# A change to a kernel

A Trainium2 kernel in raw Bass. Each change is traced through the code before it is run; then its result is given, and at the end why.

## The inputs

From the reference program:

~~~python
D_MODEL = 1024
BATCH = 1
SEQ = 256
DEPTH = 2
DEC_BATCH = 8
DEC_SEQ = 4
PAST_LEN = 1024
PAGE_SIZE = 128
HEAD_DIM = 64
MIX_W = D_MODEL
CONV_CH = MIX_W // 4
CONV_WIDTH = 31
ATTN_GROUPS = ((128, 1), (512, 4), (2048, 16))
HEADS_PER_GROUP = (MIX_W - CONV_CH) // 2 // HEAD_DIM // len(ATTN_GROUPS)
ATTN_HEADS = HEADS_PER_GROUP * len(ATTN_GROUPS)
ATTN_W = ATTN_HEADS * HEAD_DIM
ATTN_SCALE = HEAD_DIM ** -0.5
RWKV_HEADS = (MIX_W - CONV_CH - ATTN_W) // HEAD_DIM
RWKV_W = RWKV_HEADS * HEAD_DIM
LORA_DECAY = 64
LORA_AAA = 64
LORA_GATE = 128
LNX_EPS = 64e-5
ROPE_THETA = 10000.0
MEM_TOKENS = 256
XATTN_HEADS = 4
XATTN_HEAD_DIM = D_MODEL // XATTN_HEADS
D_FF = 2816
NORM_EPS = 1e-6
A_COLS = 2 * CONV_CH
B_COLS = 3 * ATTN_W
C_COLS = 3 * RWKV_W + LORA_DECAY + LORA_AAA + LORA_GATE
IN_COLS = A_COLS + B_COLS + C_COLS
F32 = jnp.float32
kernel_name = 'hymba_conv_dilated_rwkv7_macaron_step'
~~~

The reference program's inputs, by name, type and shape:

~~~text
x_prompt: float32 [1, 256, 1024]
x_sample: float32 [8, 4, 1024]
cache_conv: float32 [2, 8, 30, 256]
cache_win1_k: float32 [2, 8, 128, 2, 64]
cache_win1_v: float32 [2, 8, 128, 2, 64]
cache_win2_k: float32 [2, 8, 512, 2, 64]
cache_win2_v: float32 [2, 8, 512, 2, 64]
cache_win3_k: float32 [2, 8, 1024, 2, 64]
cache_win3_v: float32 [2, 8, 1024, 2, 64]
state_shift: float32 [2, 8, 1408]
state_wkv: float32 [2, 8, 6, 64, 64]
cache_mem_k: float32 [2, 8, 256, 4, 256]
cache_mem_v: float32 [2, 8, 256, 4, 256]
mem_prompt: float32 [1, 256, 1024]
ffn1_norm: float32 [2, 1024]
ffn1_w_gate: float32 [2, 1024, 2816]
ffn1_w_up: float32 [2, 1024, 2816]
ffn1_w_down: float32 [2, 2816, 1024]
mix_norm: float32 [2, 1024]
w_in: float32 [2, 1024, 3072]
w_out: float32 [2, 1024, 1024]
conv_w: float32 [2, 31, 256]
conv_b: float32 [2, 256]
conv_ln_g: float32 [2, 256]
conv_ln_b: float32 [2, 256]
rwkv_shift_mix: float32 [2, 1408]
rwkv_w0: float32 [2, 384]
rwkv_w_up: float32 [2, 64, 384]
rwkv_a0: float32 [2, 384]
rwkv_a_up: float32 [2, 64, 384]
rwkv_g_up: float32 [2, 128, 384]
rwkv_k_k: float32 [2, 384]
rwkv_k_a: float32 [2, 384]
rwkv_r_k: float32 [2, 6, 64]
rwkv_lnx_g: float32 [2, 384]
rwkv_lnx_b: float32 [2, 384]
xattn_norm: float32 [2, 1024]
mem_norm: float32 [2, 1024]
xattn_w_q: float32 [2, 1024, 1024]
xattn_w_kv: float32 [2, 1024, 2048]
xattn_w_o: float32 [2, 1024, 1024]
ffn2_norm: float32 [2, 1024]
ffn2_w_gate: float32 [2, 1024, 2816]
ffn2_w_up: float32 [2, 1024, 2816]
ffn2_w_down: float32 [2, 2816, 1024]
final_norm: float32 [1024]
~~~

## The kernel

This version passes the check below. Parts that the changes do not touch are left out, as marked.

~~~python
from contextlib import ExitStack
import numpy as np
import concourse.bass as bass
from concourse import mybir
F32 = mybir.dt.float32
F32R = mybir.dt.float32r
ALU = mybir.AluOpType
ACT = mybir.ActivationFunctionType
AX_X = mybir.AxisListType.X
P = 128
DEPTH, D_MODEL, D_FF = 2, 1024, 2816
TP, DEC_BATCH, DEC_SEQ = 256, 8, 4
TS = DEC_BATCH * DEC_SEQ
T = TP + TS
PAST_LEN = 1024
MEM = 256
KT = D_MODEL // P
FT = D_FF // P
HD = 64
TAPS = 31
HIST = TAPS - 1
GROUPS = ((128, 1), (512, 4), (2048, 16))
G = len(GROUPS)
CACHED = tuple(min(w, PAST_LEN) for w, _ in GROUPS)
ATTN_SCALE, X_SCALE = HD ** -0.5, 256 ** -0.5
NORM_EPS, CONV_EPS, LNX_EPS = 1e-6, 1e-5, 64e-5
HALF_DECAY = 0.5 * float(np.exp(-0.5))
NEG = -1e30
J = 3
LEVELS = (2, 4, 8, 16, 32, 64)
CHUNKS = 7 * 32 + 8
K_BANKS = (1, 2, 3, 6, 0, 7)
V_BANKS = (6, 7, 6, 7, 0, 1, 2, 3)
IN_CUT = (18, 20)
C_LO, C_G, C_K, C_R, C_V = 0, 1, 2, 5, 8
NC_TILES = 11
IN_TILES = 24
SLAB = 2048
NSLOT = 4
MEMK_EARLY = 6
K_EARLY = 4
PRESUM = {"mix": 4, "xattn": KT - 1, "ffn2": KT - 1}
STAGES = (("ffn1", 33), ("in", 12), ("wink", 4), ("winv", 4), ("out", 4), ("q", 4), ("kv", 8),
          ("memk", 8), ("memv", 8), ("o", 4), ("ffn2", 33))
UNIT = SLAB // 2
# ... lines 46 to 51 stand in the diff
for _i in range(MEMK_EARLY):
    ORDER.remove(("memk", _i))
    ORDER.insert(ORDER.index(("kv", _i + K_EARLY // 2)) + 1, ("memk", _i))
SLAB_AT = {key: n for n, key in enumerate(ORDER)}
NSLAB = len(ORDER)
UNITS, NUNIT, UNIT_OF_SLAB = {}, 0, {}
for _n, (_name, _i) in enumerate(ORDER):
    if _name not in CACHES:
        UNITS.setdefault(_name, NUNIT)
        UNIT_OF_SLAB[_n] = NUNIT
        NUNIT += 2
def kv_unit(i):
    return UNIT_OF_SLAB[SLAB_AT["kv", i // 2]] + i % 2
SLAB_OF_UNIT = {u + half: (n, half) for n, u in UNIT_OF_SLAB.items() for half in range(2)}
RUN_ENDS = (UNITS["out"], UNITS["o"], NUNIT)
ROUNDS = NSLAB // NSLOT
REST = NSLAB - ROUNDS * NSLOT
ARENA = 23910
NSTORE = 9
PAR, NPAR = {}, 0
for _name, _n in (("ffn1", 8), ("mix", 8), ("xattn", 8), ("mem", 8), ("ffn2", 8), ("final", 8), ("conv_w", 2 * TAPS),
                  ("conv_b", 2), ("conv_g", 2), ("conv_beta", 2), ("shift", NC_TILES), ("w0", J), ("a0", J),
                  ("k_k", J), ("k_a", J), ("r_k", J), ("lnx_g", J), ("lnx_b", J), ("state_shift", NC_TILES * 8),
                  ("lora", 2 * J * P)):
    PAR[_name] = NPAR
    NPAR += _n
CON, NCON = {}, 0
for _name, _n in (("ident", P), ("ones", P), ("heads", P), ("turn", P), ("cos", T), ("sin", T), ("mask", 2 * G * TP),
                  ("mask_s", G * (P + TS)), ("level1", 2 * P), ("levels", len(LEVELS) * P), ("strict", P), ("upper", P),
                  ("s_masks", 6 * TS), ("s_batch", DEC_BATCH), ("scan", J * T)):
    CON[_name] = NCON
    NCON += _n
def constants():
# ... lines 85 to 139 left out
    def done(self, ins, name=None):
        if ins is not self.last:
            self.n += 1
            ins.then_inc(self.sem, 1)
            self.last = ins
        if name is not None:
            assert self.at.setdefault(name, self.n) == self.n, name
        return ins
# ... lines 148 to 151 left out
    def value(self, l, name):
        return l * self.total + (self.total + (self.known.get(name, 1) if self.known else 1))
# ... lines 154 to 157 left out
def program(nc, x_in, mem_in, stream, small, consts, conv_hist, wkv_in, copies, outs, known=None):
    (y_out, conv_out, kv_out, shift_out, wkv_p_out, wkv_s_out, memk_out, memv_out) = outs
    known = known or {}
    with ExitStack() as ctx:
# ... lines 162 to 165 left out
        bank = [ctx.enter_context(nc.psum_tensor(f"bank{i}", [P, 512], F32)) for i in range(8)]
# ... lines 167 to 170 left out
        h_mem = sb("h_mem", [P, 2, KT, T])
        h_at = nc.sbuf_base - 2 * KT * T * 4
        h, h_free = h_mem[:, 0], h_mem[:, 1]
        h_lo, h_hi = split_at("h_lo", [P, KT, T], h_at), split_at("h_hi", [P, KT, T], h_at + KT * T * 4)
        w_hi = ctx.enter_context(nc.sbuf_tensor("w_hi", [P, NW, UNIT], F32R))
        w_lo = ctx.enter_context(nc.sbuf_tensor("w_lo", [P, NW, UNIT], F32R))
# ... lines 177 to 290 left out
        tensor_done, vector_done, scalar_done = sem("tensor_done"), sem("vector_done"), sem("scalar_done")
# ... lines 292 to 301 left out
        TL, VL, SL, PL = (Line(s, known.get(n)) for s, n in ((tensor_done, "t"), (vector_done, "v"), (scalar_done, "s"),
                                                             (pool_done, "p")))
# ... lines 304 to 406 left out
        def next_unit(u):
            return u + NW if all(not u < end <= u + NW for end in RUN_ENDS) else None
# ... lines 409 to 419 left out
        def _(pe):
# ... lines 421 to 423 left out
            for l in range(DEPTH):
                TL.begin_layer()
                free = [None] * 8
                def claim(b, released_by):
                    if free[b] is not None:
                        pe.wait_ge(*reached(l, *free[b]))
                    free[b] = released_by
# ... lines 431 to 433 left out
                def split(u, k):
                    pe.wait_ge(vector_done, VL.value(l, ("lo", u)))
                    return tuple(w[:, u % NW, :].rearrange("p (k c) -> p k c", k=k) for w in (w_hi, w_lo))
                def mm3(out, lhs, rhs, start, stop):
                    mm(out, lhs[0], rhs[0], start=start, stop=False)
                    mm(out, lhs[0], rhs[1], start=False, stop=False)
                    return mm(out, lhs[1], rhs[0], start=False, stop=stop)
# ... lines 441 to 449 left out
                def ffn(tag):
                    sum_squares(tag)
                    for t in range(FT):
# ... lines 453 to 455 left out
                        for b, o in ((gb, 0), (ub, 1)):
                            u = UNITS[tag] + 2 * t + o
                            hi, lo_ = split(u, KT)
                            for k in range(KT):
                                if t == 0 and o == 0:
                                    pe.wait_ge(vector_done, VL.value(l, (tag, "h_lo", k)))
                                i = mm3(bank[b][:, 0:T], (hi[:, k, :], lo_[:, k, :]), (h_hi[:, k, :], h_lo[:, k, :]),
                                        k == 0, k == KT - 1)
                            TL.done(i, ("unit", u))
                            TL.done(i, (tag, "up" if o else "gate", t))
                    for q in range(2 * FT):
                        half, t = divmod(q, FT)
                        u = UNITS[tag] + 2 * FT + q // 2
                        if q % 2 == 0:
                            hi, lo_ = split(u, 2)
                        if half == 0:
                            pe.wait_ge(vector_done, VL.value(l, (tag, "hid_lo", t)))
                        for d in range(4):
# ... lines 474 to 477 left out
                            i = mm3(bank[b][:, 0:T], (hi[:, q % 2, s_], lo_[:, q % 2, s_]), (hid_hi[:, t, :], hid_lo[:, t, :]),
                                    t == 0, t == FT - 1)
                        if q % 2 == 1:
                            TL.done(i, ("unit", u))
                        if t == FT - 1:
                            TL.done(i, (tag, "down", half))
                def columns(tag, first, tiles, src, src_name, banks, reader):
                    for t in tiles:
                        b = banks[t % len(banks)]
                        claim(b, reader(t))
                        hi, lo_ = split(first + t, KT)
                        for k in range(KT):
                            if t == 0:
                                pe.wait_ge(*reached(l, *src_name(k)))
                            i = mm3(bank[b][:, 0:src[0].shape[2]], (hi[:, k, :], lo_[:, k, :]), (src[0][:, k, :], src[1][:, k, :]),
                                    k == 0, k == KT - 1)
                        TL.done(i, ("unit", first + t))
                        TL.done(i, (tag, "cols", t))
# ... lines 496 to 502 left out
                def project(tiles):
                    columns("in", UNITS["in"], tiles, (h_hi, h_lo), lambda k: (VL, ("mix", "h_lo", k)), range(7), in_reader)
# ... lines 505 to 786 left out
                def apply_probs(u):
# ... lines 788 to 796 left out
                    claim(b, (SL, ("attn", u)))
# ... lines 798 to 802 left out
                    TL.done(i, ("attn", u))
                chunk_group = (0, 1, 1, 1, 1, 2, 2)
                def cache_scores(pair):
# ... lines 806 to 808 left out
                    w = arrived(SLAB_AT["wink", pair])
# ... lines 810 to 815 left out
                    TL.done(i, ("slab", SLAB_AT["wink", pair]))
# ... lines 817 to 820 left out
                                   skip_group_check=True)
                        TL.done(i, "s_scores")
                pe.wait_ge(vector_done, VL.value(l, "roped"))
                for u in range(5):
                    if u < 4:
                        scores(u)
                        cache_scores(u)
                    if u:
                        apply_probs(u - 1)
                sum_squares("mem", MEM, hm)
                claim(3, (SL, "psT"))
                claim(4, (SL, "psn"))
                pe.wait_ge(vector_done, VL.value(l, "s_probs"))
                for g in range(G):
                    o = g * (P + TS)
                    i = nc.tensor.transpose(bank[3][:, g * 64:(g + 1) * 64], ss[0:64, o:o + P], ident[0:64, 0:64])
                TL.done(i, "psT")
                for g in range(G):
                    o = g * (P + TS)
                    i = nc.tensor.transpose(bank[4][0:TS, g * 64:(g + 1) * 64], ss[0:64, o + P:o + P + TS], ident[0:64, 0:64])
                TL.done(i, "psn")
                claim(5, (SL, "s_out"))
                pe.wait_ge(scalar_done, SL.value(l, "psn"))
                for g in range(G):
                    mm(bank[5][0:64, g * P:(g + 1) * P], psn[0:TS, g, :], vtok_s[0:TS, g, :], start=g == 0, stop=False,
                       skip_group_check=True)
                pe.wait_ge(scalar_done, SL.value(l, "psT"))
                for pair_ in range(4):
                    w = arrived(SLAB_AT["winv", pair_])
                    for ch, g in enumerate(chunk_group):
                        for e in range(2):
                            i = mm(bank[5][e * 32:(e + 1) * 32, g * P:(g + 1) * P],
                                   p_rows[:, e, pair_ * 224 + ch * 32:pair_ * 224 + (ch + 1) * 32],
# ... lines 854 to 879 stand in the diff
                    columns("k", kv_unit(tiles[0]) - tiles[0], tiles, (hm_hi, hm_lo), lambda k: (VL, ("mem", "h_lo", k)), K_BANKS,
                            lambda t: (SL, ("kx", t)))
                memory_keys((0,))
                sum_squares("xattn")
                memory_keys((1,))
                memory_keys(range(2, K_EARLY))
                columns("q", UNITS["q"], range(KT), (h_hi, h_lo), lambda k: (VL, ("xattn", "h_lo", k)), range(7), lambda t: (SL, ("qx", t)))
                def sample_scores(b_):
                    if b_ == 0:
                        pe.wait_ge(scalar_done, SL.value(l, ("qx", KT - 1)))
                        claim(4, (SL, ("xexp", 8)))
                    w = arrived(SLAB_AT["memk", b_]).rearrange("p (d m) -> p d m", d=KT)
                    for half in range(2):
                        for hd in range(4):
                            dt = 2 * hd + half
                            i = mm(bank[4][hd * 32:(hd + 1) * 32, 0:MEM], qz[:, dt, b_ * 32:(b_ + 1) * 32], w[:, dt, :],
                                   start=b_ == 0 and half == 0, stop=b_ == DEC_BATCH - 1 and half == 1, skip_group_check=True)
                    TL.done(i, ("slab", SLAB_AT["memk", b_]))
                    if b_ == DEC_BATCH - 1:
                        TL.done(i, ("xs", 8))
                for n in (2, 3):
                    memory_keys((2 * n, 2 * n + 1))
                    sample_scores(n - 2)
                pe.wait_ge(scalar_done, SL.value(l, ("kx", KT - 1)))
                for u in range(8):
                    hd, qt = divmod(u, 2)
                    if qt == 0:
                        claim(hd, (SL, ("xexp", u + 1)))
                    for dt in range(2):
                        i = mm(bank[hd][:, qt * MEM:(qt + 1) * MEM], qx[:, 2 * hd + dt, qt * P:(qt + 1) * P], kx[:, 2 * hd + dt, :],
                               start=dt == 0, stop=dt == 1)
                    TL.done(i, ("xs", u))
                for n in range(4):
                    for mt in range(2):
                        claim(V_BANKS[n * 2 + mt], (SL, ("vx", n * 2 + mt)))
                    for half in range(2):
                        u = kv_unit(KT + 2 * n + half)
                        hi, lo_ = split(u, KT // 2)
                        for mt in range(2):
                            for k4 in range(KT // 2):
                                k, s_ = half * (KT // 2) + k4, slice(mt * P, (mt + 1) * P)
                                i = mm3(bank[V_BANKS[n * 2 + mt]][:, 0:256], (hm_hi[:, k, s_], hm_lo[:, k, s_]),
                                        (hi[:, k4, :], lo_[:, k4, :]), k == 0, k == KT - 1)
                            if mt:
                                TL.done(i, ("unit", u))
# ... lines 925 to 969 left out
                columns("o", UNITS["o"], range(KT), (ox_hi, ox_lo), lambda k: (VL, "oxs_lo"),
# ... lines 971 to 978 left out
        def _(act):
# ... lines 980 to 982 left out
            for l in range(DEPTH):
                SL.begin_layer()
                def copy(out, in_, name=None):
                    return SL.done(nc.scalar.copy(out, in_), name)
                def split(u):
                    if u is None:
                        return
                    act.wait_ge(*landed(l, SLAB_OF_UNIT[u][0]))
                    if u >= NW:
                        act.wait_ge(tensor_done, TL.value(l, ("unit", u - NW)))
                    else:
                        held = max(v for v in range(NUNIT) if v % NW == u % NW)
                        act.wait_ge(tensor_done, TL.value_before(l, ("unit", held)))
                    copy(w_hi[:, u % NW, :], raw_unit(u), ("hi", u))
# ... lines 997 to 1002 left out
                def rms(tag, src, rs_, n, ready, between=lambda: None, hi=None, meanwhile=lambda k: None):
# ... lines 1004 to 1010 left out
                    if hi is not None:
                        for k in range(KT):
                            meanwhile(k)
                            act.wait_ge(vector_done, VL.value(l, (tag, "h", k)))
                            copy(hi[:, k, 0:n], h[:, k, 0:n], (tag, "h_hi", k))
                def ffn(tag, ready, between=lambda: None):
                    first = UNITS[tag]
                    rms(tag, x, rs, T, ready, between, h_hi)
# ... lines 1019 to 1033 left out
                ffn("ffn1", lambda k: act.wait_ge(vector_done, VL.value_before(l, ("ffn2", "x", 1))),
                    lambda: [split(u) for u in range(NW)])
                rms("mix", x, rs, T, lambda k: act.wait_ge(vector_done, VL.value(l, ("ffn1", "x", k // 4))), hi=h_hi)
                def project(t):
                    b = t % 7
                    if t in (11, 13):
                        split(next_unit(UNITS["in"] + t))
                        return
                    act.wait_ge(tensor_done, TL.value(l, ("in", "cols", t)))
# ... lines 1043 to 1049 left out
                    split(next_unit(UNITS["in"] + t))
                for t in range(IN_CUT[0] - 2):
                    project(t)
                act.wait_ge(vector_done, VL.value(l, "shift_out"))
                SL.done(fn(tmp[:, 1, :], xs[:, C_G, :], ACT.Tanh, scale=0.5), "g_tanh")
                SL.done(fn(tmp[0:64, 0, :], xs[0:64, C_LO, :], ACT.Tanh), "lo_tanh")
                for t in range(IN_CUT[0] - 2, IN_CUT[0]):
                    project(t)
                act.wait_ge(vector_done, VL.value(l, "halves"))
                for kind in range(3):
                    for j in range(J):
                        b = (kind * J + j) % 7
                        act.wait_ge(tensor_done, TL.value(l, ("lora", kind, j)))
                        if kind == 2:
                            copy(gz[:, j, :], bank[b][:, 0:T], ("lora", kind, j))
                        else:
                            SL.done(fn((ld, aa)[kind][:, j, :], bank[b][:, 0:T], ACT.Tanh, scale=0.5,
                                       bias=halves[:, kind * J + j:kind * J + j + 1]), ("lora", kind, j))
                act.wait_ge(vector_done, VL.value(l, "kk"))
                SL.done(fn(tmp, kk, ACT.Square), "kk_sq")
                for t in range(IN_CUT[0], IN_CUT[1]):
                    project(t)
                for j in range(J):
                    act.wait_ge(tensor_done, TL.value(l, ("kk_ss", j)))
                    SL.done(fn(tmp[:, j, :], bank[j][:, 0:T], ACT.Sqrt), ("kk_norm", j))
                project(IN_CUT[1])
                act.wait_ge(vector_done, VL.value(l, "centred"))
                SL.done(fn(w_c, cl, ACT.Exp), "w_c")
                SL.done(fn(w_i, cl, ACT.Exp, scale=-1.0), "w_i")
                act.wait_ge(vector_done, VL.value(l, "before"))
                SL.done(fn(w_p, ld, ACT.Exp), "w_p")
                SL.done(fn(wmid1, mids[:, :, 1:2], ACT.Exp), "w_mid")
                for t in range(IN_CUT[1] + 1, IN_TILES):
                    project(t)
                for j in range(J):
                    act.wait_ge(tensor_done, TL.value(l, ("bonus", j)))
# ... lines 1086 to 1091 stand in the diff
                for m in range(len(LEVELS)):
                    for ct in range(2):
                        for hh in range(2):
                            act.wait_ge(tensor_done, TL.value(l, ("y", ct, m, hh)))
                            copy(ym[ct][:, hh], bank[4 * ct + hh][:, 0:J * P], ("y", ct, m, hh))
                    if m == 3:
                        token_rows(0, 2, 2)
                token_rows(0, 0, 0)
                token_rows(0, 1, 1)
                for ct in range(2):
                    if ct:
                        token_rows(1, 2, 0)
                        token_rows(1, 0, 7)
                        token_rows(1, 1, 2)
                    act.wait_ge(tensor_done, TL.value(l, ("r", ct)))
                    copy(rm, bank[6][:, 0:J * P], ("r", ct))
                    act.wait_ge(tensor_done, TL.value(l, ("u", ct)))
                    copy(um, bank[7][:, 0:J * P], ("u", ct))
                    act.wait_ge(tensor_done, TL.value(l, ("o_state", ct)))
                    copy(oT[:, :, ct * P:(ct + 1) * P], bank[4][:, 0:J * P].rearrange("p (j t) -> p j t", j=J), ("o", ct))
                for kind in range(3):
                    act.wait_ge(tensor_done, TL.value(l, ("tok", 2, kind)))
                    copy(tok2[0:TS, kind], bank[2 + kind][0:TS, 0:J * P], ("tok", 2, kind))
                act.wait_ge(tensor_done, TL.value(l, "s_r0"))
                copy(tmp_s, bank[5][:, 0:J * TS], "s_r0")
                act.wait_ge(tensor_done, TL.value(l, "s_y"))
                copy(sy[0:TS], bank[0][0:TS, 0:2 * J * TS].rearrange("p (h c) -> p h c", h=2), "s_y")
                act.wait_ge(tensor_done, TL.value(l, ("r", 2)))
                copy(rm2[0:TS], bank[6][0:TS, 0:J * P], ("r", 2))
                act.wait_ge(tensor_done, TL.value(l, ("u", 2)))
                copy(um2[0:TS], bank[7][0:TS, 0:J * P], ("u", 2))
                act.wait_ge(tensor_done, TL.value(l, "s_o"))
                copy(oT[:, :, TP:T], bank[4][:, 0:J * TS].rearrange("p (j t) -> p j t", j=J), ("o", 2))
# ... lines 1125 to 1132 left out
                    SL.done(fn(tmp_ln[:, j, :], bank[(3, 5, 6)[j]][:, 0:T], ACT.Sqrt, bias=LNX_EPS, scale=1.0 / HD), ("ln_var", j))
                for ct in range(3):
                    act.wait_ge(tensor_done, TL.value(l, ("vtok", ct)))
                    if ct < 2:
                        copy(vtok[:, ct], bank[4 + ct][:, 0:G * P].rearrange("p (g c) -> p g c", g=G), ("vtok", ct))
                    else:
                        copy(vtok_s[0:TS], bank[4 + ct][0:TS, 0:G * P].rearrange("p (g c) -> p g c", g=G), ("vtok", ct))
                act.wait_ge(vector_done, VL.value(l, "conv_norm"))
                SL.done(fn(yc2, ycv, ACT.Tanh, scale=0.5), "conv_tanh")
                act.wait_ge(vector_done, VL.value(l, "rwkv_out"))
                copy(h_hi[:, 0:2, :], h[:, 0:2, :])
                copy(h_hi[:, 5:5 + J, :], h[:, 5:5 + J, :], "mix_hi")
                def probs(u):
                    qt = u % 2
                    n = G * (qt + 1) * P
                    act.wait_ge(vector_done, VL.value(l, ("nmax", u)))
                    SL.done(fn(sp_[:, qt, 0:n], sp_[:, qt, 0:n], ACT.Exp, scale=ATTN_SCALE, bias=astat[:, 1, u:u + 1],
                               accum_out=astat[:, 2, u:u + 1]), ("exp", u))
                for u in range(5):
                    if u < 4:
                        probs(u)
                    if u:
                        if u == 1:
                            act.wait_ge(mem_landed, 16 * l + 16)
                        square("mem", memx, MEM, 2 * u - 2, hm)
                        square("mem", memx, MEM, 2 * u - 1, hm)
                        v = u - 1
                        hh, qt = divmod(v, 2)
                        for kt in range(qt + 1):
                            act.wait_ge(tensor_done, TL.value(l, ("pT", v, kt)))
                            copy(spT[:, v % 2, :, kt, :], bank[4 + kt][:, 0:G * P].rearrange("p (g c) -> p g c", g=G), ("pT", v, kt))
                        act.wait_ge(tensor_done, TL.value(l, ("attn", v)))
# ... lines 1165 to 1170 stand in the diff
                act.wait_ge(tensor_done, TL.value(l, "psn"))
                copy(psn[0:TS], bank[4][0:TS, 0:G * 64].rearrange("p (g c) -> p g c", g=G), "psn")
                act.wait_ge(vector_done, VL.value(l, "p_clear"))
                ps = bank[3][:, 0:G * 64].rearrange("p (g e d h t) -> p g e d h t", g=G, e=2, d=4, h=2)
                copy(p_own[:, :, :, 0:8], bank[3][:, 0:64].rearrange("p (e d c) -> p e d c", e=2, d=4))
                for hh in range(2):
                    copy(p_own[:, :, :, 32 + 4 * hh:32 + 4 * hh + 100:33], ps[:, 1, :, :, hh])
# ... lines 1178 to 1185 stand in the diff
                    copy(hm_hi[:, k, :], hm[:, k, :], ("mem", "h_hi", k))
                act.wait_ge(tensor_done, TL.value(l, "s_out"))
                copy(s_out[0:64], bank[5][0:64, 0:G * P], "s_out")
                act.wait_ge(tensor_done, TL.value(l, "s_attn"))
                for hh in range(2):
                    r_ = slice(hh * HD, (hh + 1) * HD)
                    o6 = bank[6][r_, 0:G * 64].rearrange("p (g e d h t) -> p g e d h t", g=G, e=2, d=4, h=2)
                    for g in range(G):
# ... lines 1194 to 1200 stand in the diff
                    act.wait_ge(vector_done, VL.value(l, ("x_out", k)))
                def memory_keys(t):
                    act.wait_ge(tensor_done, TL.value(l, ("k", "cols", t)))
                    copy(kx[:, t, :], bank[K_BANKS[t % 6]][:, 0:MEM], ("kx", t))
                    split(next_unit(kv_unit(t)))
                act.wait_ge(stored, store_value(l, "wkv_s"))
                rms("xattn", x, rs, T, out_done, lambda: split(next_unit(UNITS["out"] + KT - 1)), h_hi,
                    lambda k: memory_keys(k // 4) if k % 4 == 0 else None)
                for t in range(2, K_EARLY):
                    memory_keys(t)
                for t in range(KT):
                    act.wait_ge(tensor_done, TL.value(l, ("q", "cols", t)))
                    copy(qx[:, t, :], bank[t % 7][:, 0:T])
                    if t == 0:
                        act.wait_ge(vector_done, VL.value(l, "qz_clear"))
                    copy(qz_own[:, t], bt(bank[t % 7][:, TP:T]), ("qx", t))
                    split(next_unit(UNITS["q"] + t))
                for t in range(K_EARLY, KT):
                    memory_keys(t)
                def xexp(u):
                    src = bank[u // 2][:, (u % 2) * MEM:(u % 2 + 1) * MEM] if u < 8 else bank[u - 4][:, 0:MEM]
                    act.wait_ge(vector_done, VL.value(l, ("xnmax", unit_head(u))))
                    SL.done(fn(px[:, u, :], src, ACT.Exp, scale=X_SCALE, bias=xstat[:, 1, u:u + 1],
                               accum_out=xstat[:, 2, u:u + 1]), ("xexp", u))
                for n in range(4):
                    xexp(2 * n)
                    split(next_unit(kv_unit(KT + 2 * n)))
                    xexp(2 * n + 1)
                    for mt in range(2):
                        m = 2 * n + mt
                        act.wait_ge(tensor_done, TL.value(l, ("vx", m)))
                        copy(vx[:, mt, n * 256:(n + 1) * 256], bank[V_BANKS[m]][:, 0:256], ("vx", m))
# ... lines 1233 to 1256 left out
                split(UNITS["o"])
                act.wait_ge(tensor_done, TL.value(l, "oxsT"))
                copy(sample_out(ox_hi), head_columns(), "oxs_hi")
                for u in range(1, NW):
                    split(UNITS["o"] + u)
                def ready2(k):
                    if k:
                        split(next_unit(UNITS["o"] + k - 1))
# ... lines 1265 to 1267 left out
                ffn("ffn2", ready2, lambda: split(next_unit(UNITS["o"] + KT - 1)))
# ... lines 1269 to 1271 left out
        def _(dve):
# ... lines 1273 to 1277 left out
            for l in range(DEPTH):
# ... lines 1279 to 1285 left out
                def low(out, src, hi, name=None):
                    D(tt(out, src, hi.bitcast(F32), ALU.subtract), name)
                def split(u):
                    if u is not None:
                        dve.wait_ge(scalar_done, SL.value(l, ("hi", u)))
                        low(w_lo[:, u % NW, :], raw_unit(u), w_hi[:, u % NW, :], ("lo", u))
                def normalise(tag, src, dst, rs_, n, parts=None, meanwhile=lambda k: None):
# ... lines 1293 to 1295 left out
                    for k in range(KT + 1):
# ... lines 1297 to 1299 left out
                        if k and parts:
                            dve.wait_ge(scalar_done, SL.value(l, (tag, "h_hi", k - 1)))
                            low(parts[1][:, k - 1, 0:n], dst[:, k - 1, 0:n], parts[0][:, k - 1, 0:n], (tag, "h_lo", k - 1))
                def ffn(tag):
                    first = UNITS[tag]
                    normalise(tag, x, h, rs, T, (h_hi, h_lo))
                    for t in range(FT):
# ... lines 1307 to 1315 left out
                        low(hid_lo[:, t, :], hid[:, t, :], hid_hi[:, t, :], (tag, "hid_lo", t))
# ... lines 1317 to 1324 left out
                for u in range(NW):
# ... lines 1326 to 1329 left out
                normalise("mix", x, h, rs, T, (h_hi, h_lo))
# ... lines 1331 to 1335 left out
                for t in range(NC_TILES):
# ... lines 1337 to 1342 left out
                    split(next_unit(UNITS["in"] + t))
                D(cp(shift_o[:, :, 0:1], f_p[:, :, TP:TP + 1]))
                D(cp(shift_o[:, :, 1:], f_s[:, :, :, DEC_SEQ]), "shift_out")
                for ch in range(2):
                    split(next_unit(UNITS["in"] + 11 + 2 * ch))
# ... lines 1348 to 1351 left out
                    dve.wait_ge(tensor_done, TL.value(l, ("in", "cols", b)))
# ... lines 1353 to 1356 left out
                    split(next_unit(UNITS["in"] + 12 + 2 * ch))
                split(next_unit(UNITS["in"] + 15))
# ... lines 1359 to 1362 left out
                split(next_unit(UNITS["in"] + 16))
                split(next_unit(UNITS["in"] + 17))
# ... lines 1365 to 1380 left out
                split(next_unit(UNITS["in"] + IN_CUT[0]))
                split(next_unit(UNITS["in"] + IN_CUT[0] + 1))
# ... lines 1383 to 1393 left out
                split(next_unit(UNITS["in"] + IN_CUT[1]))
# ... lines 1395 to 1498 left out
                            o = 160 + 4 * hh + 34 * t2
                            D(cp(q_own[r_, :, :, o:o + 2], own(2, hh)[:, :, :, 2 * t2:2 * t2 + 2]),
                              "q_rows" if (hh, t2) == (1, 1) else None)
                sm_mask = c("s_masks", 6 * TS, rows=TS).rearrange("p (k s) -> p k s", k=6)
                i32 = ident[0:TS, 0:TS]
                for hh in range(2):
                    dve.wait_ge(tensor_done, TL.value(l, ("s_pair", hh)))
                    pv = bank[hh][0:TS, 0:5 * J * TS].rearrange("p (k j s) -> p k j s", k=5, j=J)
                    so = sm[0:TS, hh].rearrange("p k (j s) -> p k j s", j=J)
                    D(tt(so[:, 0], pv[:, 0], b3(sm_mask[:, 0]), ALU.mult))
                    D(tt(so[:, 1], pv[:, 0], b3(sm_mask[:, 1]), ALU.mult))
                    D(tt(so[:, 2:6], pv[:, 1:5], sm_mask[:, 2:6].unsqueeze(2).to_broadcast([TS, 4, J, TS]), ALU.mult), ("s_pair", hh))
                    settle()
                    D(tt(so[:, 0], so[:, 0], b3(i32), ALU.add))
                    D(tt(so[:, 2], so[:, 2], b3(i32), ALU.add), ("s_masked", hh))
                settle()
                dve.wait_ge(tensor_done, TL.value(l, "s_xinc"))
                D(tt(sm[0:TS, :, 2], sm[0:TS, :, 2], bank[1][0:TS, 0:2 * J * TS].rearrange("p (h c) -> p h c", h=2), ALU.add), "s_x")
                sel = c("s_batch", DEC_BATCH, rows=TS).unsqueeze(2).to_broadcast([TS, DEC_BATCH, P])
                def select(j):
                    s_ = slice(j * P, (j + 1) * P)
                    if j:
                        dve.wait_ge(tensor_done, TL.value(l, ("s_state", j - 1)))
                    D(tt(vsel[0:TS], b3(tok2[0:TS, 2, s_], DEC_BATCH), sel, ALU.mult))
                    dve.wait_ge(scalar_done, SL.value(l, ("u", 2)))
                    D(tt(usel[0:TS], b3(um2[0:TS, s_], DEC_BATCH), sel, ALU.mult), ("s_sel", j))
                def next_states(j):
                    dve.wait_ge(tensor_done, TL.value(l, ("s_state", j)))
                    w = wkv_s[:, j]
                    D(tt(w, w, bank[j][:, :].rearrange("p (b v) -> p b v", b=DEC_BATCH), ALU.add), ("s_state", j))
                    settle()
                    D(tt(w, w, wend[:, j, 2:].unsqueeze(2).to_broadcast([P, DEC_BATCH, HD]), ALU.mult), "wkv_s" if j == J - 1 else None)
# ... lines 1531 to 1536 stand in the diff
                      "conv_mean" if ch else None)
                for j in range(J):
                    dve.wait_ge(tensor_done, TL.value(l, ("ln_mu", j)))
                    D(stt(oT[:, j, :], bank[(3, 5, 6)[j]][:, 0:T], -1.0 / HD, oT[:, j, :], ALU.mult, ALU.add), ("ln_mu", j))
                next_states(0)
                select(1)
                dve.wait_ge(scalar_done, SL.value(l, "conv_std"))
                D(nc.vector.reciprocal(yc2[:, 0, :], yc2[:, 0, :]))
                settle()
                for ch in range(2):
                    D(tt(ycv[:, ch, :], ycv[:, ch, :], yc2[:, 0, :], ALU.mult))
                settle()
                for ch in range(2):
                    D(ts(ycv[:, ch, :], ycv[:, ch, :], pr("conv_g", ch), pr("conv_beta", ch), ALU.mult, ALU.add),
                      "conv_norm" if ch else None)
                next_states(1)
                select(2)
                for j in range(J):
                    dve.wait_ge(scalar_done, SL.value(l, ("ln_var", j)))
                D(nc.vector.reciprocal(tmp_ln, tmp_ln))
                D(tt(bon, bon, xs[:, C_V:C_V + J, :], ALU.mult))
                settle()
                D(tt(oT, oT, tmp_ln, ALU.mult))
                settle()
                for j in range(J):
                    D(ts(oT[:, j, :], oT[:, j, :], pr("lnx_g", j), pr("lnx_b", j), ALU.mult, ALU.add))
                settle()
                D(tt(oT, oT, bon, ALU.add))
                next_states(2)
                dve.wait_ge(scalar_done, SL.value(l, "conv_tanh"))
                D(ts(yc2, yc2, 0.5, 0.5, ALU.mult, ALU.add))
                D(tt(h[:, 5:5 + J, :], oT, gz, ALU.mult))
# ... lines 1569 to 1579 left out
                    settle()
                    D(ts(s_, s_, astat[0:rows, 3, u:u + 1], None, ALU.mult), name)
                def unit(u):
                    qt = u % 2
                    return sp_[:, qt, 0:G * (qt + 1) * P]
                def masked(u):
                    qt = u % 2
                    b = (2 * u) % 4
                    if u >= 2:
                        dve.wait_ge(tensor_done, TL.value(l, ("pT", u - 2, (u - 2) % 2)))
                    if qt == 0:
                        dve.wait_ge(tensor_done, TL.value(l, ("scores", u, 1)))
                        D(tt(unit(u).rearrange("p (g k) -> p g k", g=G), bank[b][:, 0:G * P].rearrange("p (g k) -> p g k", g=G),
                             mask[:, 0, :, 0:P], ALU.add), ("masked", u, 0))
                    else:
                        dve.wait_ge(tensor_done, TL.value(l, ("scores", u, 0)))
                        D(tt(sp_[:, 1, 0:2 * TP], bank[b][:, :], mask[:, 1, 0:2, :].rearrange("p g k -> p (g k)"), ALU.add),
                          ("masked", u, 0))
                        dve.wait_ge(tensor_done, TL.value(l, ("scores", u, 1)))
                        D(tt(sp_[:, 1, 2 * TP:], bank[b + 1][:, 0:TP], mask[:, 1, 2, :], ALU.add), ("masked", u, 1))
                    softmax_in(u, unit(u))
                for pair_ in range(2):
                    masked(2 * pair_)
                    if pair_ == 0:
                        dve.wait_ge(scalar_done, SL.value(l, "mix_hi"))
                        low(h_lo[:, 0:2, :], h[:, 0:2, :], h_hi[:, 0:2, :])
                        low(h_lo[:, 5:5 + J, :], h[:, 5:5 + J, :], h_hi[:, 5:5 + J, :], "mix_lo")
                    masked(2 * pair_ + 1)
                    for u in (2 * pair_, 2 * pair_ + 1):
                        softmax_out(u, unit(u), ("probs", u))
                dve.wait_ge(tensor_done, TL.value(l, "s_scores"))
                D(tt(ss[0:64], bank[1][0:64, 0:G * (P + TS)], c("mask_s", G * (P + TS), rows=64), ALU.add), "s_scores")
                softmax_in(4, ss[0:64], 64)
# ... lines 1613 to 1623 stand in the diff
                    dve.wait_ge(tensor_done, TL.value(l, ("out", "cols", t)))
                    D(tt(x[:, t, :], bank[t % 7][:, 0:T], x[:, t, :], ALU.add), ("x_out", t))
                dve.wait_ge(stored, store_value(l, "wkv_s"))
                D(nc.vector.memset(qz, 0.0), "qz_clear")
                split(next_unit(UNITS["out"] + KT - 1))
                normalise("xattn", x, h, rs, T, (h_hi, h_lo), lambda k: split(next_unit(kv_unit(k // 4))) if k in (0, 4) else None)
                for t in range(2, K_EARLY):
                    split(next_unit(kv_unit(t)))
                for t in range(KT):
                    split(next_unit(UNITS["q"] + t))
                for t in range(K_EARLY, KT):
                    split(next_unit(kv_unit(t)))
                def two_units(hd):
                    if hd < 4:
                        return bank[hd][:, :].rearrange("p (q m) -> p q m", q=2), slice(2 * hd, 2 * hd + 2)
                    return bank[4][:, 0:MEM].unsqueeze(1), slice(8, 9)
                def row_max(hd):
                    src, u = two_units(hd)
                    dve.wait_ge(tensor_done, TL.value(l, ("xs", u.stop - 1)))
                    D(nc.vector.tensor_reduce(xstat[:, 0, u], src, AX_X, ALU.max))
                    settle()
                    D(ts(xstat[:, 1, u], xstat[:, 0, u], -X_SCALE, None, ALU.mult), ("xnmax", hd))
                def weigh(hd):
                    src, u = two_units(hd)
                    n = u.stop - u.start
                    dve.wait_ge(scalar_done, SL.value(l, ("xexp", u.stop - 1)))
                    D(nc.vector.reciprocal(xstat[:, 3, u], xstat[:, 2, u]))
                    settle()
                    D(tt(px[:, u, :], px[:, u, :], xstat[:, 3, u].unsqueeze(2).to_broadcast([P, n, MEM]), ALU.mult), ("xprobs", hd))
                row_max(0)
                dve.wait_ge(tensor_done, TL.value(l, ("xs", 7)))
                D(nc.vector.memset(pz, 0.0), "pz_clear")
# ... lines 1656 to 1663 left out
                for d in range(4):
                    dve.wait_ge(scalar_done, SL.value(l, ("ox", d)))
                    low(ox_lo[:, 2 * d:2 * d + 2, 0:TP], bank[d][:, :].rearrange("p (a c) -> p a c", a=2),
                        ox_hi[:, 2 * d:2 * d + 2, 0:TP], ("ox_lo", d))
                split(UNITS["o"])
                dve.wait_ge(scalar_done, SL.value(l, "oxs_hi"))
                low(sample_out(ox_lo), head_columns(), sample_out(ox_hi), "oxs_lo")
                for u in range(1, NW):
                    split(UNITS["o"] + u)
                for t in range(KT):
                    if t:
                        split(next_unit(UNITS["o"] + t - 1))
                    dve.wait_ge(tensor_done, TL.value(l, ("o", "cols", t)))
                    b = (5, 6, 7, 0, 1, 2, 3)[t % 7]
                    D(tt(x[:, t, :], bank[b][:, 0:T], x[:, t, :], ALU.add), ("x_o", t))
                split(next_unit(UNITS["o"] + KT - 1))
# ... lines 1680 to 1693 left out
def in_order():
    conv, attn, rwkv = 0, 512, 512 + 1152
    starts = [rwkv + 1152, rwkv + 1280] + [rwkv + 384 + P * j for j in range(J)] + [rwkv + P * j for j in range(J)]
    starts += [rwkv + 768 + P * j for j in range(J)] + [conv, conv + 256, conv + 128, conv + 384]
    starts += [attn + P * j for j in range(9)]
# ... lines 1699 to 1701 left out
def pack_layer(i, l):
# ... lines 1703 to 1712 left out
    parts = {"ffn1": pack_ffn(i, l, "ffn1"), "in": pack_columns(i["w_in"][l][:, in_order()]), "wink": pad(kc), "winv": pad(vc),
# ... lines 1714 to 1716 left out
    return np.stack([parts[name][n] for name, n in ORDER])
def pack_small(i, l):
    c0 = in_order()[:NC_TILES * P] - 1664
    def cols(v):
        return v.reshape(-1, P).T
    lora = np.concatenate([np.concatenate([i["rwkv_w_up"][l], i["rwkv_a_up"][l]], 0), i["rwkv_g_up"][l]], 1)
    parts = [cols(i["ffn1_norm"][l]), cols(i["mix_norm"][l]), cols(i["xattn_norm"][l]), cols(i["mem_norm"][l]),
             cols(i["ffn2_norm"][l]), cols(i["final_norm"]), i["conv_w"][l].reshape(TAPS, 2, P).transpose(2, 1, 0).reshape(P, -1),
             cols(i["conv_b"][l]), cols(i["conv_ln_g"][l]), cols(i["conv_ln_b"][l]), cols(i["rwkv_shift_mix"][l][c0]),
             cols(i["rwkv_w0"][l]), cols(i["rwkv_a0"][l]), cols(i["rwkv_k_k"][l]), cols(i["rwkv_k_a"][l]),
             cols(i["rwkv_r_k"][l].reshape(-1)), cols(i["rwkv_lnx_g"][l]), cols(i["rwkv_lnx_b"][l]),
# ... lines 1728 to 1802 left out
~~~

## The check

Each version is built for the chip and then run in the instruction-level simulator with its race detector on. The run must end, and the outputs must be finite and agree with the reference within bounds. A version can fail by a data race, a semaphore race, a deadlock, NaN or inf, wrong values, a read of memory that it has not written, or a refusal by the build. The simulator fills memory that was never written with NaN and refuses most reads of bytes that still belong to an earlier tile. The race detector takes semaphore waits and drains, with what follows from them, as order. Queue order serves between TensorE's matmuls and transposes, except in the row-tile case below; on another engine it does not order a compute instruction's write after an earlier compute instruction's read, whatever the distance. It also counts as data races, when nothing orders them, two engines on one PSUM bank and 32-partition quadrant, reads included; two matmuls from different row tiles of one tiling mode into one bank and quadrant; and two Pool instructions in which different Q7 cores both read or both write the same 16 partitions, the cores being counted from each operand's start partition. A wait on an engine's compute instruction covers its earlier compute instructions. Most reads of SBUF or PSUM bytes last written under another tensor's name are refused, padding included.

## Change 1, to the kernel above

~~~diff
--- before.py
+++ after.py
@@ -46,6 +46,9 @@
 NW = 3
 CACHES = ("wink", "winv", "memk", "memv")
 ORDER = [(_name, _i) for _name, _n in STAGES for _i in range(_n)]
+for _i, _next in ((0, ("wink", 0)), (1, ("winv", 1))):
+    ORDER.remove(("out", _i))
+    ORDER.insert(ORDER.index(_next), ("out", _i))
 for _i in range(K_EARLY // 2):
     ORDER.remove(("kv", _i))
     ORDER.insert(ORDER.index(("q", 0)), ("kv", _i))
@@ -854,26 +857,30 @@
                                    w[:, e * 896 + ch * P:e * 896 + (ch + 1) * P], start=False, stop=pair_ == 3, skip_group_check=True)
                     TL.done(i, ("slab", SLAB_AT["winv", pair_]))
                 TL.done(i, "s_out")
+                attn_tiles = range(2, 2 + G)
+                other_tiles = (0, 1, *range(2 + G, KT))
+                def out_part(t, tiles):
+                    hi, lo_ = split(UNITS["out"] + t, KT)
+                    for k in tiles:
+                        i = mm3(bank[t][:, 0:T], (hi[:, k, :], lo_[:, k, :]), (h_hi[:, k, :], h_lo[:, k, :]),
+                                k == other_tiles[0], k == attn_tiles[-1])
+                    return i
+                pe.wait_ge(vector_done, VL.value(l, "mix_lo"))
+                for t in range(NW):
+                    claim(t, (VL, ("x_out", t)))
+                for t in range(2):
+                    out_part(t, other_tiles)
                 claim(6, (SL, "s_attn"))
                 pe.wait_ge(scalar_done, SL.value(l, "s_out"))
                 for g in range(G):
                     i = nc.tensor.transpose(bank[6][:, g * 64:(g + 1) * 64], s_out[0:64, g * P:(g + 1) * P], ident[0:64, 0:64])
                 TL.done(i, "s_attn")
-                attn_tiles = range(2, 2 + G)
-                for part in (0, 1):
-                    for t in range(NW):
-                        hi, lo_ = split(UNITS["out"] + t, KT)
-                        if part == 0:
-                            claim(t, (VL, ("x_out", t)))
-                            pe.wait_ge(vector_done, VL.value(l, "mix_lo"))
-                        else:
-                            pe.wait_ge(vector_done, VL.value(l, "attn_lo"))
-                        for k in attn_tiles if part else (0, 1, *range(2 + G, KT)):
-                            i = mm3(bank[t][:, 0:T], (hi[:, k, :], lo_[:, k, :]), (h_hi[:, k, :], h_lo[:, k, :]),
-                                    k == 0, k == attn_tiles[-1])
-                        if part:
-                            TL.done(i, ("unit", UNITS["out"] + t))
-                            TL.done(i, ("out", "cols", t))
+                out_part(2, other_tiles)
+                pe.wait_ge(vector_done, VL.value(l, "attn_lo"))
+                for t in range(NW):
+                    i = out_part(t, attn_tiles)
+                    TL.done(i, ("unit", UNITS["out"] + t))
+                    TL.done(i, ("out", "cols", t))
                 columns("out", UNITS["out"], range(NW, KT), (h_hi, h_lo), lambda k: (VL, "attn_lo"), range(7),
                         lambda t: (VL, ("x_out", t)))
                 def memory_keys(tiles):
@@ -1086,6 +1093,8 @@
                     copy(bon[:, j, :], bank[3 + j][:, 0:T], ("bonus", j))
                 act.wait_ge(vector_done, VL.value(l, "primed"))
                 act.dma_start(wkv_s, wkv_in[l]).then_inc(wkv_landed, 16)
+                for u in range(2):
+                    split(UNITS["out"] + u)
                 def token_rows(ct, kind, b):
                     act.wait_ge(tensor_done, TL.value(l, ("tok", ct, kind)))
                     copy(tok[:, kind], bank[b][:, 0:J * P], ("tok", ct, kind))
@@ -1165,6 +1174,9 @@
                         r_ = slice(hh * HD, (hh + 1) * HD)
                         copy(h[r_, 2:2 + G, qt * P:(qt + 1) * P], bank[6 + hh][r_, 0:G * P].rearrange("p (g c) -> p g c", g=G),
                              ("attn", v))
+                split(UNITS["out"] + 2)
+                act.wait_ge(scalar_done, SL.value(l, ("attn", 3)))
+                copy(h_hi[:, 2:2 + G, 0:TP], h[:, 2:2 + G, 0:TP], "attn_hi_p")
                 act.wait_ge(vector_done, VL.value(l, ("nmax", 4)))
                 SL.done(fn(ss[0:64], ss[0:64], ACT.Exp, scale=ATTN_SCALE, bias=astat[0:64, 1, 4:5],
                            accum_out=astat[0:64, 2, 4:5]), ("exp", 4))
@@ -1178,8 +1190,6 @@
                     for t2 in range(2):
                         o = 160 + 4 * hh + 34 * t2
                         copy(p_own[:, :, :, o:o + 2], ps[:, 2, :, :, hh, 2 * t2:2 * t2 + 2], "psT" if (hh, t2) == (1, 1) else None)
-                for u in range(NW):
-                    split(UNITS["out"] + u)
                 root("mem", mem_rs, MEM)
                 for k in range(KT):
                     act.wait_ge(vector_done, VL.value(l, ("mem", "h", k)))
@@ -1194,7 +1204,7 @@
                         copy(h[r_, 2 + g, TP:T].rearrange("p (d e t) -> p e d t", e=2, t=DEC_SEQ), o6[:, g, :, :, hh],
                              "s_attn" if (hh, g) == (1, G - 1) else None)
                 act.wait_ge(scalar_done, SL.value(l, "s_attn"))
-                copy(h_hi[:, 2:2 + G, :], h[:, 2:2 + G, :], "attn_hi")
+                copy(h_hi[:, 2:2 + G, TP:T], h[:, 2:2 + G, TP:T], "attn_hi")
                 def out_done(k):
                     if k:
                         split(next_unit(UNITS["out"] + k - 1))
@@ -1531,6 +1541,8 @@
                 dve.wait_ge(scalar_done, SL.value(l, ("tok", 2, 2)))
                 select(0)
                 query_rows()
+                for u in range(2):
+                    split(UNITS["out"] + u)
                 dve.wait_ge(tensor_done, TL.value(l, ("conv", "mean")))
                 for ch in range(2):
                     D(stt(ycv[:, ch, :], bank[7][:, 0:T], -1.0 / 256, ycv[:, ch, :], ALU.mult, ALU.add),
@@ -1613,11 +1625,12 @@
                 dve.wait_ge(tensor_done, TL.value(l, ("attn", 3)))
                 D(nc.vector.memset(p_rows, 0.0), "p_clear")
                 softmax_out(4, ss[0:64], "s_probs", 64)
-                for u in range(NW):
-                    split(UNITS["out"] + u)
+                split(UNITS["out"] + 2)
+                dve.wait_ge(scalar_done, SL.value(l, "attn_hi_p"))
+                low(h_lo[:, 2:2 + G, 0:TP], h[:, 2:2 + G, 0:TP], h_hi[:, 2:2 + G, 0:TP])
                 normalise("mem", memx, hm, mem_rs, MEM, (hm_hi, hm_lo))
                 dve.wait_ge(scalar_done, SL.value(l, "attn_hi"))
-                low(h_lo[:, 2:2 + G, :], h[:, 2:2 + G, :], h_hi[:, 2:2 + G, :], "attn_lo")
+                low(h_lo[:, 2:2 + G, TP:T], h[:, 2:2 + G, TP:T], h_hi[:, 2:2 + G, TP:T], "attn_lo")
                 for t in range(KT):
                     if t:
                         split(next_unit(UNITS["out"] + t - 1))
~~~

### Trace

1. Hunks in order.
   - ORDER: ("out",0) moves before ("wink",0), and ("out",1) before ("winv",1).
   - PE: `out_part` opens banks 0 and 1 before the s_attn transposes and bank 2 after them; the attn tiles close all three.
   - ACT: splits of units out+0 and out+1 after "primed"; split of out+2 after the probs loop, with a new copy "attn_hi_p"; the old three-split loop goes; "attn_hi" shrinks to columns TP:T.
   - DVE: splits of out+0 and out+1 after `query_rows()`; split of out+2, then a `low` on 0:TP, before `normalise("mem", ...)`; "attn_lo" shrinks to TP:T.

2. Slab numbers. ffn1 takes 0..32 and in takes 33..44. Then out0 is 45, wink0..3 are 46..49, winv0 is 50, out1 is 51, winv1..3 are 52..54, out2 is 55 and out3 is 56. The first insert finds wink0 after the removal, and the second finds winv1. Each key stays once, so NSLAB remains 122. kv0 and kv1 still go before q0, and the memk keys follow their kv keys.

3. Unit numbers. Caches have no unit. ffn1 is 0..65, in is 66..89, out is 90..97. `UNITS.setdefault` meets out0 first, giving 90, and out1 gives 92 and 93, so `UNITS["out"] + t` still names column t. RUN_ENDS still contains 90: `next_unit(87..89)` is None, and 90, 91 and 92 are split by hand exactly once per engine. `next_unit(90)` is 93 as before. `pack_layer` stacks by ORDER, so the data follow.

4. Can ACT block at `split(UNITS["out"] + u)` after "primed"? For 90 it waits for slab 45 and `("unit", 87)`; for 91 it waits for `("unit", 88)`. ACT has by then run `project(t)` through t=23, which waits for `("in","cols",23)`, unit 89. With four slots, slab 45 replaces slab 41 (units 82, 83), whose low parts DVE makes in the in phase: the split of 89 already stands at `IN_CUT[1]`. The wait is met.

5. Overwrite of w slots. Unit 90 goes to slot 0, last read by PE for unit 87; ACT waits for that unit. DVE writes w_lo after `SL.value(l, ("hi", u))`, which follows ACT's wait, so PE's reads of w_lo are covered transitively. Unit 92 in slot 2 waits for unit 89 the same way. w_hi and w_lo are separate `nc.sbuf_tensor` allocations in the printed lines.

6. Does holding slab 45 starve the caches? wink3 (49) shares its slot and needs low parts 90 and 91, made by DVE after `query_rows()`, before it reaches the attention softmax. DVE needs only hi 90 and 91 from ACT, issued before ACT's level loop. PE needs wink3 only in `cache_scores(3)`. No edge runs back from those splits to wink3.

7. Slab 51 for unit 92. It follows 49 and 50 and replaces wink1 (47). wink0 and wink1 are released by `cache_scores(0)` and `cache_scores(1)`. ACT reaches `split(UNITS["out"] + 2)` after `("attn", 3)`, which PE issues after `cache_scores(3)`. winv0 (50) replaces 46, winv1 (52) replaces 48, winv2 (53) replaces 49, and winv3 (54) replaces winv0, released by the first winv trip. Slab 55 waits for units 92 and 93; 93 is split after out column 0, and 54 lies before 55, so winv is not held behind it. The lines that issue the slab DMAs and form the release values are left out; from the printed keys no cycle appears.

8. Is there a cycle between ACT and DVE around exp 4? DVE runs `softmax_in(4, ...)`, waits for `("attn", 3)`, clears p_rows and runs `softmax_out(4, ...)`, which takes ACT's exp 4. ACT before exp 4 does split 92, a wait on its own `("attn", 3)` and "attn_hi_p"; none needs DVE beyond steps 4 to 7. DVE then splits 92 and finds "attn_hi_p" already past. `normalise("mem", ...)` pairs with ACT's root and hm_hi loop, neither of which waits for the new PE work.

9. PE order. After s_out it waits for "mix_lo", made in DVE's first pair, then claims banks 0..2. The DVE readers of scores in banks 0..3 and of bank 1 s_scores precede "s_probs", which PE has already awaited. Should the mem sum sit in one of these banks, the claim waits for its reader, and ACT's root does not need s_attn. ACT's s_out copy needs the hm loop only, so `pe.wait_ge(scalar_done, SL.value(l, "s_out"))` returns. `out_part(2, other_tiles)` needs lo 92, which DVE makes before the mem normalise.

10. Accumulation. other_tiles is (0,1,5,6,7) and attn_tiles is 2,3,4. `k == other_tiles[0]` starts at k=0 alone and `k == attn_tiles[-1]` stops at k=4 alone. Each open group owns its bank; the transposes go to bank 6, and the Trainium skill's PSUM page limits a first_mm clear to the bank and quadrants written. The order of sums matches the old code.

11. The aliasing. h_mem holds h then h_free; h_lo starts at `h_at`, on h itself, and h_hi at `h_at + KT * T * 4`, on h_free. So the DVE `low` overwrites h in place. Could the early 0:TP `low` destroy h still to be read? The remaining h reader of tiles 2:5 is ACT's "attn_hi", now TP:T only; the 0:TP reader is "attn_hi_p", which DVE awaits. The s_attn copies write TP:T only, under the name h, and those columns are not yet h_lo. Bytes are disjoint and keep their names.

12. Are h[.., 0:TP] complete at "attn_hi_p"? v=0..3 covers both partition halves and both query tiles, all up to `("attn", 3)`, which ACT awaits on scalar_done. On ACT queue order alone would not do, and the wait is there.

13. h_hi tiles 2:5 are now written earlier. PE's old reads for in are long awaited, and out_part on other_tiles reads 0, 1 and 5..7 only. Any scratch view of h_free would be in the omitted allocations; no printed line reads it there.

14. Coverage of the unnamed `low` on 0:TP: it is an earlier DVE instruction than "attn_lo", and PE waits for "attn_lo" before `out_part(t, attn_tiles)`; columns 3..7 use the same wait. The removed per-part waits are all replaced: mix_lo once, attn_lo once, lo through `split`.

15. Operands: F32R targets with ACT copies and DVE subtracts of SBUF, the same kinds as before with a 256 or 32 column slice. The name "attn_hi_p" is new and used once, so the assert in `done` holds.

16. Forecast: no fault follows from the printed lines. The riskiest access is the early in-place h_lo write over h columns 0:TP, closed by `dve.wait_ge(scalar_done, SL.value(l, "attn_hi_p"))` and the narrowed "attn_hi". The remaining doubt lies in the omitted slab queue and the scratch layout of h_free. A pass is expected.

Verdict before the run: it passes the check (chance of passing: 80 in 100).

### Result

The version passed the check. It also gave the right result on a Trainium2 chip.

## Why change 1 passed

A near version failed with a data race:

~~~text
RaceCondition: Single-core race (core 0)
READ(h_mem) without proper synchronization with prior op WRITE(h_mem) which is Activation instruction #306, but this READ is only synchronized with Activation instructions through #305.
Prior Instruction I-15008 : ACT TensorCopy wait:S[tensor_done]>=676 out=[dt.float32@h_mem_set+295616:[[4608, 64], [288, 3], [1, 128]]] in=[dt.float32@bank7_set+32768:[[512, 64], [1, 384]]]  update:S[scalar_done]++1
Current Instruction I-15012 : ACT TensorCopy out=[dt.float32r@h_hi_50_set+576:[[2304, 128], [288, 3], [1, 256]]] in=[dt.float32@h_mem_set+576:[[4608, 128], [288, 3], [1, 256]]]  update:S[scalar_done]++1
~~~

From that version to this one:

~~~diff
--- before.py
+++ after.py
@@ -1176,4 +1176,5 @@
                              ("attn", v))
                 split(UNITS["out"] + 2)
+                act.wait_ge(scalar_done, SL.value(l, ("attn", 3)))
                 copy(h_hi[:, 2:2 + G, 0:TP], h[:, 2:2 + G, 0:TP], "attn_hi_p")
                 act.wait_ge(vector_done, VL.value(l, ("nmax", 4)))
~~~

The riskiest spot is the new copy `copy(h_hi[:, 2:2 + G, 0:TP], h[:, 2:2 + G, 0:TP], "attn_hi_p")`. It reads what ACT itself wrote into h in the probs loop, the last time under `("attn", v)` with v=3. Only `split(UNITS["out"] + 2)` stands between writer and reader on that queue, and its waits name slab arrival and `("unit", 89)`, not that write. The line `act.wait_ge(scalar_done, SL.value(l, ("attn", 3)))` supplies the order.

The near version lacks just this line. Its message pairs ACT TensorCopy I-15008, bank7 into partitions 64 up of h_mem, with I-15012, which reads h_mem and writes h_hi with 3 tiles of 256 columns. The read was synchronized through Activation #305, while the write is #306. Bank 7 and 64 partitions fit `bank[6 + hh]` with hh=1. The offset 295616 is 64 rows of 4608, two tiles of 288 and 128 columns, so the write starts at column 128 and qt=1; hence v=3.

The rule comes from the message and the check: queue order on ACT does not make an earlier write visible to a later read; a semaphore wait does. The later in-place `low` on h_lo is held by DVE's wait on "attn_hi_p", and "attn_hi" now reads only TP:T.

The trace in hindsight. The forecast was right. Step 12 decided it: it named ACT's own wait on `("attn", 3)` and said queue order alone would not do, which the near run bears out. Step 11 closed the in-place overwrite soundly.

Step 7 holds in "ACT reaches `split(UNITS["out"] + 2)` after `("attn", 3)`, which PE issues after `cache_scores(3)`": PE's `apply_probs(3)` runs at u=4, `cache_scores(3)` at u=3, and ACT's wait on tensor_done for `("attn", 3)` covers PE's earlier instructions. Recounted, the slab numbers 45, 51 and 55, units 90 to 97 and the tile lists hold. 

Steps 7, 9 and 13 rested partly on left-out lines: slab release, the bank of the mem sum, and scratch views of h_free. The passing run settles these doubts for the simulator, and the correct chip result agrees.

To carry over. When a copy is split so that part of it runs earlier on the engine that produced its input, check for a semaphore wait on that engine's own last write before the new read.
